# Hand-over of the token-tail partial sums: which engine copies them out of PSUM, where in each loop, and how the tiles are numbered

A Trainium2 kernel in raw Bass, reviewed for correctness before it was run.

## The reference

~~~python
import math
import jax
import jax.numpy as jnp
from jax import lax
import numpy as np
D_MODEL = 2048
BATCH = 1
SEQ = 512
DEPTH = 2
DEC_BATCH = 8
DEC_SEQ = 1
PAST_LEN = 512
PAGE_SIZE = 128
N_META = 16
NORM_EPS = 1e-6
POOL_WIDTH = D_MODEL // 2
POOL_WINDOWS = (2, 4, 8, 16)
POOL_GROUP = POOL_WIDTH // len(POOL_WINDOWS)
POOL_CTX = max(POOL_WINDOWS) - 1
ATTN_WIDTH = D_MODEL // 2
DA_HEADS = 8
DA_VDIM = ATTN_WIDTH // DA_HEADS
DA_QKDIM = DA_VDIM // 2
DA_SCALE = DA_QKDIM ** -0.5
ROT_DIM = DA_QKDIM // 4
ROPE_THETA = 500000.0
LAMBDA_INIT = 0.8 - 0.6 * math.exp(-0.3 * 0)
Q_BLOCK = 128
EVEN_SPLITS = [POOL_WIDTH, 2 * POOL_WIDTH, 2 * POOL_WIDTH + ATTN_WIDTH,
               2 * POOL_WIDTH + 2 * ATTN_WIDTH, 2 * POOL_WIDTH + 3 * ATTN_WIDTH]
EVEN_IN = 2 * POOL_WIDTH + 4 * ATTN_WIDTH
GLA_HEADS = 4
GLA_KW = D_MODEL // 2
GLA_VW = D_MODEL
GLA_KDIM = GLA_KW // GLA_HEADS
GLA_VDIM = GLA_VW // GLA_HEADS
GLA_RANK = 16
GLA_TAU = 16.0
GLA_CHUNK = 64
ODD_SPLITS = [GLA_KW, 2 * GLA_KW, 2 * GLA_KW + GLA_VW, 2 * GLA_KW + 2 * GLA_VW]
ODD_IN = 2 * GLA_KW + 2 * GLA_VW + GLA_RANK
kernel_name = 'meta_pool_diffattn_gla_decode_step'
def rms_norm(x, g):
    xf = x.astype(jnp.float32)
    y = xf * lax.rsqrt(jnp.mean(xf * xf, axis=-1, keepdims=True) + NORM_EPS)
    return (y * g.astype(jnp.float32)).astype(x.dtype)
def partial_rope(x, positions):
    half = ROT_DIM // 2
    inv = jnp.power(ROPE_THETA, -jnp.arange(half, dtype=jnp.float32) * 2.0 / ROT_DIM)
    ang = positions.astype(jnp.float32)[:, None] * inv[None, :]
    cos = jnp.cos(ang)[None, :, None, None, :]
    sin = jnp.sin(ang)[None, :, None, None, :]
    xf = x.astype(jnp.float32)
    x1 = xf[..., :half]
    x2 = xf[..., half:ROT_DIM]
    out = jnp.concatenate([x1 * cos - x2 * sin, x2 * cos + x1 * sin, xf[..., ROT_DIM:]], axis=-1)
    return out.astype(x.dtype)
def multiscale_pool(u, prev, positions):
    T = u.shape[1]
    ext = jnp.concatenate([prev.astype(u.dtype), u], axis=1)
    cs = jnp.cumsum(ext.astype(jnp.float32), axis=1)
    cs = jnp.pad(cs, ((0, 0), (1, 0), (0, 0)))
    means = []
    for gi, w in enumerate(POOL_WINDOWS):
        c0, c1 = gi * POOL_GROUP, (gi + 1) * POOL_GROUP
        hi = cs[:, POOL_CTX + 1:POOL_CTX + 1 + T, c0:c1]
        lo = cs[:, POOL_CTX + 1 - w:POOL_CTX + 1 - w + T, c0:c1]
        cnt = jnp.minimum(w, positions + 1).astype(jnp.float32)
        means.append((hi - lo) / cnt[None, :, None])
    mean = jnp.concatenate(means, axis=-1)
    return (mean - u.astype(jnp.float32)).astype(u.dtype), ext[:, -POOL_CTX:]
def diff_attn_prompt(q, k, v, lam):
    B, L = q.shape[0], q.shape[1]
    n_blk = -(-L // Q_BLOCK)
    pad = n_blk * Q_BLOCK - L
    qb = jnp.pad(q, ((0, 0), (0, pad), (0, 0), (0, 0), (0, 0)))
    qb = qb.reshape(B, n_blk, Q_BLOCK, DA_HEADS, 2, DA_QKDIM).transpose(1, 0, 2, 3, 4, 5)
    starts = jnp.arange(n_blk, dtype=jnp.int32) * Q_BLOCK
    key_pos = jnp.arange(L, dtype=jnp.int32)
    def block(args):
        q_blk, start = args
        q_pos = start + jnp.arange(Q_BLOCK, dtype=jnp.int32)
        s = jnp.einsum('bqhmd,bkhmd->bhmqk', q_blk, k).astype(jnp.float32) * DA_SCALE
        s = jnp.where(key_pos[None, :] <= q_pos[:, None], s, -jnp.inf)
        p = jax.nn.softmax(s, axis=-1)
        pd = p[:, :, 0] - lam * p[:, :, 1]
        return jnp.einsum('bhqk,bkhe->bqhe', pd.astype(v.dtype), v)
    o = lax.map(block, (qb, starts))
    return o.transpose(1, 0, 2, 3, 4).reshape(B, n_blk * Q_BLOCK, DA_HEADS, DA_VDIM)[:, :L]
def diff_attn_sample(q, k, v, k_past, v_past, lam):
    S = q.shape[1]
    P = k_past.shape[1]
    s_past = jnp.einsum('bqhmd,bkhmd->bhmqk', q, k_past).astype(jnp.float32)
    s_new = jnp.einsum('bqhmd,bkhmd->bhmqk', q, k).astype(jnp.float32)
    s_new = jnp.where(jnp.tril(jnp.ones((S, S), dtype=bool)), s_new, -jnp.inf)
    p = jax.nn.softmax(jnp.concatenate([s_past, s_new], axis=-1) * DA_SCALE, axis=-1)
    pd = (p[:, :, 0] - lam * p[:, :, 1]).astype(v.dtype)
    return (jnp.einsum('bhqk,bkhe->bqhe', pd[..., :P], v_past)
            + jnp.einsum('bhqk,bkhe->bqhe', pd[..., P:], v))
def even_layer(h, positions, pool_prev, kv_past, pre_g, post_g, w_in, pool_w, pool_scale,
               lq1, lk1, lq2, lk2, subln_g, w_out):
    B, T, _ = h.shape
    z = rms_norm(h, pre_g) @ w_in
    u, pool_gate, q, k, v, attn_gate = jnp.split(z, EVEN_SPLITS, axis=-1)
    d, pool_state = multiscale_pool(u, pool_prev, positions)
    pool_out = jnp.einsum('btgc,gcd->btgd', d.reshape(B, T, len(POOL_WINDOWS), POOL_GROUP), pool_w)
    pool_out = pool_out.reshape(B, T, POOL_WIDTH) * pool_scale
    q = partial_rope(q.reshape(B, T, DA_HEADS, 2, DA_QKDIM), positions)
    k = partial_rope(k.reshape(B, T, DA_HEADS, 2, DA_QKDIM), positions)
    v = v.reshape(B, T, DA_HEADS, DA_VDIM)
    lam = (jnp.exp(jnp.sum(lq1.astype(jnp.float32) * lk1.astype(jnp.float32)))
           - jnp.exp(jnp.sum(lq2.astype(jnp.float32) * lk2.astype(jnp.float32))) + LAMBDA_INIT)
    if kv_past is None:
        o = diff_attn_prompt(q, k, v, lam)
    else:
        o = diff_attn_sample(q, k, v, kv_past[0], kv_past[1], lam)
    o = rms_norm(o, subln_g) * (1.0 - LAMBDA_INIT)
    mix = jnp.concatenate([pool_out * jax.nn.silu(pool_gate),
                           o.reshape(B, T, ATTN_WIDTH) * jax.nn.silu(attn_gate)], axis=-1)
    h = h + rms_norm(mix @ w_out, post_g)
    return h, k.reshape(B, T, DA_HEADS, 2 * DA_QKDIM), v, pool_state
def gla_scan(q, k, v, g, s0, chunk):
    B, T = q.shape[0], q.shape[1]
    n = T // chunk
    def to_chunks(a):
        return a.reshape(B, n, chunk, GLA_HEADS, a.shape[-1]).transpose(1, 0, 3, 2, 4)
    causal = jnp.tril(jnp.ones((chunk, chunk), dtype=bool))[:, :, None]
    def step(state, xs):
        qc, kc, vc, gc = xs
        b = jnp.cumsum(gc, axis=2)
        o_inter = jnp.einsum('bhtd,bhde->bhte', qc * jnp.exp(b), state)
        decay = jnp.exp(jnp.where(causal, b[:, :, :, None, :] - b[:, :, None, :, :], -jnp.inf))
        scores = jnp.einsum('bhtsd,bhsd->bhts', qc[:, :, :, None, :] * decay, kc)
        o = o_inter + jnp.einsum('bhts,bhse->bhte', scores, vc)
        b_last = b[:, :, -1:, :]
        state = (jnp.exp(b_last[:, :, 0, :])[..., None] * state
                 + jnp.einsum('bhsd,bhse->bhde', kc * jnp.exp(b_last - b), vc))
        return state, o
    state, o = lax.scan(step, s0.astype(jnp.float32),
                        (to_chunks(q), to_chunks(k), to_chunks(v), to_chunks(g)))
    o = o.transpose(1, 0, 3, 2, 4).reshape(B, T, GLA_HEADS, GLA_VDIM)
    return o, state
def odd_layer(h, s0, has_meta, pre_g, post_g, w_in, wa2, ba, norm_g, w_out):
    B, T, _ = h.shape
    z = rms_norm(h, pre_g) @ w_in
    q, k, v, gate, lr = jnp.split(z, ODD_SPLITS, axis=-1)
    q = q.reshape(B, T, GLA_HEADS, GLA_KDIM) * (GLA_KDIM ** -0.5)
    k = k.reshape(B, T, GLA_HEADS, GLA_KDIM)
    v = v.reshape(B, T, GLA_HEADS, GLA_VDIM)
    g = jax.nn.log_sigmoid((lr @ wa2 + ba).astype(jnp.float32)) / GLA_TAU
    g = g.reshape(B, T, GLA_HEADS, GLA_KDIM)
    if has_meta:
        o_m, st = gla_scan(q[:, :N_META], k[:, :N_META], v[:, :N_META], g[:, :N_META], s0, N_META)
        o_r, st = gla_scan(q[:, N_META:], k[:, N_META:], v[:, N_META:], g[:, N_META:], st, GLA_CHUNK)
        o = jnp.concatenate([o_m, o_r], axis=1)
    else:
        o, st = gla_scan(q, k, v, g, s0, T)
    o = rms_norm(o.astype(h.dtype), norm_g).reshape(B, T, GLA_VW) * jax.nn.silu(gate)
    h = h + rms_norm(o @ w_out, post_g)
    return h, st
def setup_inputs(seed: int = 0) -> dict:
    key = jax.random.key(seed)
    ks = jax.random.split(key, 32)
    f32 = jnp.float32
    n_pages = PAST_LEN // PAGE_SIZE
    n_used = DEC_BATCH * n_pages
    n_phys = n_used + max(1, n_used // 4)
    nrm = lambda i, shape, s: jax.random.normal(ks[i], shape, f32) * s
    gain = lambda i, n: 1.0 + 0.02 * jax.random.normal(ks[i], (n,), f32)
    page_table = jax.random.permutation(ks[6], n_phys)[:n_used].reshape(DEC_BATCH, n_pages).astype(jnp.int32)
    return {
        'x_prompt': nrm(0, (BATCH, SEQ, D_MODEL), 1.0),
        'x_sample': nrm(1, (DEC_BATCH, DEC_SEQ, D_MODEL), 1.0),
        'cache_k': nrm(2, (n_phys, PAGE_SIZE, DA_HEADS, 2 * DA_QKDIM), 1.0),
        'cache_v': nrm(3, (n_phys, PAGE_SIZE, DA_HEADS, DA_VDIM), 1.0),
        'state_pool': nrm(4, (DEC_BATCH, POOL_CTX, POOL_WIDTH), 1.0),
        'state_gla': nrm(5, (DEC_BATCH, GLA_HEADS, GLA_KDIM, GLA_VDIM), 1.0),
        'page_table': page_table,
        'meta_tokens': nrm(7, (N_META, D_MODEL), 1.0),
        'pre_norm_0': gain(8, D_MODEL),
        'post_norm_0': gain(9, D_MODEL),
        'w_in_0': nrm(10, (D_MODEL, EVEN_IN), D_MODEL ** -0.5),
        'pool_w_0': nrm(11, (len(POOL_WINDOWS), POOL_GROUP, POOL_GROUP), POOL_GROUP ** -0.5),
        'pool_scale_0': gain(12, POOL_WIDTH),
        'lambda_q1_0': nrm(13, (DA_QKDIM,), 0.1),
        'lambda_k1_0': nrm(14, (DA_QKDIM,), 0.1),
        'lambda_q2_0': nrm(15, (DA_QKDIM,), 0.1),
        'lambda_k2_0': nrm(16, (DA_QKDIM,), 0.1),
        'subln_0': gain(17, DA_VDIM),
        'w_out_0': nrm(18, (POOL_WIDTH + ATTN_WIDTH, D_MODEL), (POOL_WIDTH + ATTN_WIDTH) ** -0.5),
        'pre_norm_1': gain(19, D_MODEL),
        'post_norm_1': gain(20, D_MODEL),
        'w_in_1': nrm(21, (D_MODEL, ODD_IN), D_MODEL ** -0.5),
        'gla_wa2_1': nrm(22, (GLA_RANK, GLA_KW), GLA_RANK ** -0.5),
        'gla_ba_1': nrm(23, (GLA_KW,), 0.01),
        'gla_norm_1': gain(24, GLA_VDIM),
        'w_out_1': nrm(25, (GLA_VW, D_MODEL), GLA_VW ** -0.5),
    }
def reference(x_prompt, x_sample, cache_k, cache_v, state_pool, state_gla, page_table, meta_tokens,
              pre_norm_0, post_norm_0, w_in_0, pool_w_0, pool_scale_0, lambda_q1_0, lambda_k1_0,
              lambda_q2_0, lambda_k2_0, subln_0, w_out_0,
              pre_norm_1, post_norm_1, w_in_1, gla_wa2_1, gla_ba_1, gla_norm_1, w_out_1):
    B = x_prompt.shape[0]
    Bd, S = x_sample.shape[0], x_sample.shape[1]
    meta = jnp.broadcast_to(meta_tokens[None].astype(x_prompt.dtype), (B, N_META, D_MODEL))
    h_p = jnp.concatenate([meta, x_prompt], axis=1)
    L = h_p.shape[1]
    pos_p = jnp.arange(L, dtype=jnp.int32)
    pos_s = PAST_LEN + jnp.arange(S, dtype=jnp.int32)
    n_pages = page_table.shape[1]
    k_past = cache_k[page_table].reshape(Bd, n_pages * PAGE_SIZE, DA_HEADS, 2, DA_QKDIM)
    v_past = cache_v[page_table].reshape(Bd, n_pages * PAGE_SIZE, DA_HEADS, DA_VDIM)
    h_s = x_sample
    for layer in range(DEPTH):
        if layer % 2 == 0:
            pool_zero = jnp.zeros((B, POOL_CTX, POOL_WIDTH), h_p.dtype)
            h_p, k_new_p, v_new_p, pool_new_p = even_layer(
                h_p, pos_p, pool_zero, None, pre_norm_0, post_norm_0, w_in_0, pool_w_0, pool_scale_0,
                lambda_q1_0, lambda_k1_0, lambda_q2_0, lambda_k2_0, subln_0, w_out_0)
            h_s, k_new_s, v_new_s, pool_new_s = even_layer(
                h_s, pos_s, state_pool, (k_past, v_past), pre_norm_0, post_norm_0, w_in_0, pool_w_0,
                pool_scale_0, lambda_q1_0, lambda_k1_0, lambda_q2_0, lambda_k2_0, subln_0, w_out_0)
        else:
            s_zero = jnp.zeros((B, GLA_HEADS, GLA_KDIM, GLA_VDIM), jnp.float32)
            h_p, gla_new_p = odd_layer(h_p, s_zero, True, pre_norm_1, post_norm_1, w_in_1,
                                       gla_wa2_1, gla_ba_1, gla_norm_1, w_out_1)
            h_s, gla_new_s = odd_layer(h_s, state_gla, False, pre_norm_1, post_norm_1, w_in_1,
                                       gla_wa2_1, gla_ba_1, gla_norm_1, w_out_1)
    gla_new_p = gla_new_p.astype(state_gla.dtype)
    gla_new_s = gla_new_s.astype(state_gla.dtype)
    return (h_p[:, N_META:], h_s, k_new_p, v_new_p, pool_new_p, gla_new_p,
            k_new_s, v_new_s, pool_new_s, gla_new_s)
_drawn_inputs = setup_inputs
def setup_inputs(seed=0):
    import zlib
    import numpy as np
    out = dict(_drawn_inputs(seed))
    spreads = {}
    factors = {'post_norm_0': 2.733,
     'pool_scale_0': 3.887,
     'subln_0': 4.21,
     'post_norm_1': 4.969,
     'gla_ba_1': 8.0,
     'gla_norm_1': 5.005}
    for name, (base, spread) in spreads.items():
        noise = np.random.default_rng([zlib.crc32(name.encode()), seed]).standard_normal(out[name].shape)
        drawn = base * np.exp(spread * noise) if base else spread * noise
        out[name] = jnp.asarray(drawn.astype(out[name].dtype))
    for name, factor in factors.items():
        out[name] = (out[name] * factor).astype(out[name].dtype)
    return out
~~~

## The kernel before

This version failed with a data race:

~~~text
PsumBankConflict: PSUM bank conflict (core 0): Activation READ(proj1) and the earlier PE WRITE(proj1) both use PSUM bank 3, partitions 0-31, and nothing orders them: the earlier instruction is PE instruction #5263 and engine Activation is only synchronized with PE instructions through #5251. Two engines may not access one 2048-byte PSUM bank within the same 32-partition quadrant at the same time, reads included and whether or not their bytes overlap (here partitions 0-127 on PE and 0-127 on Activation): the bank is one single-ported RAM per partition and the hardware does not arbitrate. On trn2 the NEFF runs to completion and NRT reports TRAINIUM_NC_ERROR_TYPE_PSUM_COLLISION (NRT_EXEC_COMPLETED_WITH_ERR, code 1004), a colliding read can return corrupted data and a colliding Activation or DVE write is mostly dropped; measured for every pairing of a PE write, an Activation read or write and a DVE read or write in one block, clean across quadrants and across banks. Order the two with a semaphore wait, or put them on different banks. (neuron-cc's scheduler fences such pairs, in a pass concourse does not run; Tile serializes the accesses to each PSUM bank.)
Prior Instruction I-11931 :  PE Matmult out=[dt.float32@proj1_set+512:[[1024, 128], [1, 24]]] in=[dt.float32r@xhi_set+8552:[[8576, 128], [1, 24]], dt.float32r@whi_set+3968:[[4096, 128], [1, 128]]] start_tensor_calc=False stop_tensor_calc=True tile_size=(128, 128) tile_position=(0, 0)  update:S[s_tile]++1
[cut]
~~~

Parts that the change does not touch are left out, as marked.

~~~python
from contextlib import ExitStack
import numpy as np
import concourse.bass as bass
from concourse import mybir
F32 = mybir.dt.float32
F32R = mybir.dt.float32r
I32 = mybir.dt.int32
ALU = mybir.AluOpType
ACT = mybir.ActivationFunctionType
AX = mybir.AxisListType
P = 128
D = 2048
KT = D // P
HC = KT // 2
META, SEQ, NB = 16, 512, 8
TP = META + SEQ
T = TP + NB
TH = T // 2
TT = 4
TAIL = TP - TT * P
TB = T - TT * P
EPS = 1e-6
NH, PAIRS = 8, 4
PAGE, NPG = 128, 4
SCALE = 64 ** -0.5
LAM_INIT = 0.2
CTX = 15
GH, GK, GV, RANK, TAU = 4, 256, 512, 16, 16.0
SUB = 32
PRE0, POST0, PRE1, POST1, PSC, BA, GN, SUBG, SUBG8 = 0, 16, 32, 48, 64, 72, 80, 84, 85
C_U, C_PG, C_Q, C_K, C_V, C_AG = (1024 * i for i in range(6))
G_Q, G_K, G_V, G_G, G_LR = 0, 1024, 2048, 4096, 6144
KOFF = [0, 32, 96, 192]
KLEN = 320
PHYS = 40
TILE_ORDER = [0, 4, 1, 2, 3]
SS_COLS = [(0, TP // 2), (TP // 2, TP), (TP, T)]
# ... lines 38 to 49 left out
KB = 4
KEY_FETCH = {12: [0, 1], 13: [2, 3], 16: [4], 17: [5, 6], 18: [7]}
QUERY_FETCH = {14: [0, 1, 2, 3], 16: [4], 17: [5, 6], 18: [7]}
VALUE_FETCH = {19: [0, 1], 20: [2, 3], 23: [4, 5, 6, 7]}
KEY_SUM = {11: [0], 12: [1], 13: [2, 3], 14: [4, 5], 15: [6, 7]}
PAIR_TILES = ["qA", "kA", "qB", "kB", "vA", "gA", "vB", "gB", "u0", "u1", "p0", "p1"]
PAIR_PLAN = {
# ... lines 57 to 63 left out
HEAD_LINKS = 14
PAIR_LINKS_ACT, HEAD_LINKS_ACT = 8, 12
HEAD_TILES = ["v0", "v1", "v2", "v3", "q0", "q1", "k0", "k1", "g0", "g1", "g2", "g3"]
HEAD_PLAN = {
# ... lines 68 to 72 left out
PAIR_OPS = [x for s in range(24) for x in PAIR_PLAN.get(s, "").split()]
HEAD_OPS = [x for s in range(24) for x in HEAD_PLAN.get(s, "").split()]
PAIR_JOBS = [x for x in PAIR_OPS if x not in [f"S{t}{h}" for t in range(5) for h in "AB"]]
HEAD_JOBS = [x for x in HEAD_OPS if x[0] != "B"]
JOBS = {"pair": PAIR_JOBS, "head": HEAD_JOBS}
BY_ACT = {"pair": [j for j in PAIR_JOBS if j[:2] in ("KT", "VT", "SS", "UT", "SN")],
          "head": [j for j in HEAD_JOBS if j[:2] in ("VT", "OC", "SS")]}
BY_DVE = {p: [j for j in JOBS[p] if j not in BY_ACT[p]] for p in JOBS}
ATTN = [f"{t}A" for t in range(5)] + ["0B", "1B", "s"] + [f"{t}B" for t in range(2, 5)]
SCORES = [x for x in ATTN if x != "s"]
N_OUT0 = len(PAIR_TILES) * PAIRS
N_LR = N_OUT0 + KT
N_HEAD = N_LR + 1
N_OUT1 = N_HEAD + len(HEAD_TILES) * GH
FIRST_TILES = (0, N_OUT0, N_OUT1)
def tail_count(n):
    return n + 1 if isinstance(n, int) and n < N_LR else n
def raw_halves_after(n):
    return 1 + (4 if n + 1 == N_LR else 2 if n + 1 in FIRST_TILES else 0)
X_SPLIT = {"in0": 0, "out0": KT, "in1": 2 * KT, "out1": 3 * KT}
X_ORDER = {"in0": list(range(KT)), "out0": [0, 1, 2, 3, 4, 5, 8, 9, 10, 11, 12, 13, 6, 14, 15, 7],
           "in1": list(range(KT)), "out1": list(range(KT))}
def constants():
    ident = np.eye(P)
    causal = np.where(np.arange(P)[None, :] <= np.arange(P)[:, None], 0.0, -1e30)
    rot = np.zeros((P, P))
    rows = np.arange(P) % 64
    for r in range(P):
        if rows[r] < 8:
            rot[r + 8, r] = -1.0
        elif rows[r] < 16:
            rot[r - 8, r] = 1.0
    pos = np.concatenate([np.arange(TP), np.full(NB, 512)]).astype(np.float64)
# ... lines 106 to 120 left out
    both = np.concatenate([ident, np.ones((P, P)), stack], 1)
    first = np.concatenate([causal, rot, cos, sin, tail], 1)
    count = np.stack([1.0 / np.minimum(w, np.arange(16) + 1) for w in (2, 4, 8, 16)]).reshape(1, 64)
    first = np.concatenate([first, np.repeat(count, P, 0)], 1)
    lower = (np.arange(P)[:, None] <= np.arange(P)[None, :]).astype(float)
    fold = (np.arange(P)[:, None] % 32 == np.arange(NB)[None, :]).astype(float)
    lower = np.concatenate([lower, fold], 1)
    return [np.ascontiguousarray(a, dtype=np.float32) for a in (both, first, lower)]
def build(nc, A, O, n_both, n_first, n_second):
    y_prompt, y_sample, k_prompt, v_prompt, pool_prompt, gla_prompt, k_sample, v_sample, pool_sample, gla_sample = O
    ctx = ExitStack()
    with ctx:
        def sb(name, shape, dt=F32, where=ctx):
            return where.enter_context(nc.sbuf_tensor(name, shape, dt))
        def sem(name):
            return ctx.enter_context(nc.semaphore(name))
        h_dram = nc.dram_tensor("h_residual", [2, KT, P, T], F32, kind="Internal").ap()
        q_dram = nc.dram_tensor("q_sample_rows", [PAIRS, NB, 2 * P], F32, kind="Internal").ap()
        sn_dram = nc.dram_tensor("new_key_scores", [PAIRS, NB, 4], F32, kind="Internal").ap()
        vs_dram = nc.dram_tensor("v_sample_rows", [GH, NB, GV], F32, kind="Internal").ap()
# ... lines 141 to 152 left out
        xtail = sb("xtail", [P, KT, TB])
        parts = sb("parts", [P, P])
        ident, ones, stack = both[:, 0:P], both[:, P:2 * P], both[:, 2 * P:2 * P + TB]
        tzf = tz[:].rearrange("p a t -> p (a t)")
        tef = te[:].rearrange("p a t -> p (a t)")
        rstdf = rstd[:].rearrange("p a t -> p (a t)")
        proj = [ctx.enter_context(nc.psum_tensor(f"proj{i}", [P, 2, 512], F32)) for i in range(2)]
        score = ctx.enter_context(nc.psum_tensor("score", [P, 1024], F32))
        scratch = [ctx.enter_context(nc.psum_tensor(f"scratch{i}", [P, 512], F32)) for i in range(2)]
# ... lines 162 to 171 left out
        s_xtail, s_rawread = sem("s_xtail"), sem("s_rawread")
        s_parts, s_pcopy = sem("s_parts"), sem("s_pcopy")
        s_evac = sem("s_evac")
        s_xhi, s_x = sem("s_xhi"), sem("s_x")
# ... lines 176 to 332 left out
        def tile_out(par):
            return proj[par][:].rearrange("p b n -> p (b n)")[:, 0:T].rearrange("p (a t) -> p a t", a=2)
        def parts_of(par):
            return proj[par][:, 1, P:2 * P]
        sq_of = [tzf, tef]
# ... lines 338 to 357 left out
        def _(sp):
# ... lines 359 to 377 left out
            sp.wait_ge(s_cols, 1)
            sp.dma_start(first[:], A["first"]).then_inc(s_c0, 16)
            sp.dma_start(pages[:], A["page_table"].rearrange("b (o n) -> o (b n)", o=1)).then_inc(s_c0, 16)
            for i, name in enumerate(("lambda_q1_0", "lambda_k1_0", "lambda_q2_0", "lambda_k2_0")):
# ... lines 382 to 466 left out
        def _(pool):
# ... lines 468 to 485 left out
            with pool.Fori(0, PAIRS) as g:
                pair(g)
            def out_proj(r, n0, i, par, last=False, narrow=False):
                n, slot = n0 + 2 * i + par, (2 * (n0 + par) + 2) % 4
                if not last:
# ... lines 491 to 520 left out
        def _(act):
            chain = Chain(s_a, act)
            def split(n, kc, par, width=P):
                act.wait_ge(s_raw[kc], n * 16 + 16)
                act.wait_ge(s_tile, n + 1)
                act.activation(whi[:, 2 * par + kc, :, 0:width], wraw[:, kc, :, 0:width], ACT.Copy).then_inc(s_hi, 1)
            def copy_parts(count, par):
                act.wait_ge(s_parts, count)
                act.copy(parts[:], parts_of(par)).then_inc(s_pcopy, 1)
            def square(r, j, k, src, ready=None):
                if not (isinstance(k, int) and r == 1 and k < 2):
# ... lines 532 to 542 left out
            act.wait_ge(s_init, 1)
            act.sem_inc(s_tile, 2)
            act.sem_inc(s_fa, 2)
            for s_credit in (s_kout, s_qk, s_snr, *s_vout, s_uout, exp_done.sem, *s_sout, s_gout):
                act.sem_inc(s_credit, 1)
            squares = [x[:].rearrange("p k t -> p (k t)")[:, a:a + D] for x, a in ((xhi, 0), (xhi, D), (xhi, 2 * D), (xhi, 3 * D), (xlo, 0))]
            for i in range(1, 20, 2):
# ... lines 550 to 578 left out
            def x_hi(stage, a, b):
                for i in range(a, b):
                    k = X_ORDER[stage][i]
                    if i == 0:
                        act.wait_ge(s_tile, (N_OUT0 if stage == "out0" else N_OUT1) + 2)
                        act.wait_ge(*(free_d.at("pair", "PO11", PAIRS - 2) if stage == "out0" else (s_head, GH - 1)))
                    if stage == "out0" and k == 6:
                        act.wait_ge(*free_d.at("pair", "PO01", PAIRS - 1))
                    if stage == "out0" and k == 7:
                        act.wait_ge(*free_d.at("pair", "PO11", PAIRS - 1))
                    if stage == "out0" and k == 14:
                        act.wait_ge(s_mix, 1)
                    if stage == "out1" and k >= 12:
                        act.wait_ge(s_mix, 2 + k - 12)
                    act.activation(xhi[:, k, :], mix[:, k, :], ACT.Copy).then_inc(s_xhi, 1)
            def pair(g, last=False):
# ... lines 595 to 629 left out
                                              bias=small[0:2 * TAIL, 2:3], scale=SCALE, accum_out=small[0:2 * TAIL, 4:5])
                    last.then_inc(exp_done.sem, 1)
                def o_square(hb):
                    act.wait_ge(*free_d.at("pair", f"O{TT}{'AB'[hb]}", g))
                    act.activation(pd[:, 0:TP], oT[:, 0:TP], ACT.Square).then_inc(osq_ready.sem, 1)
                def o_rstd(hb):
                    x, half = "AB"[hb], TP // 2
                    for a in range(2):
                        act.wait_ge(*full.at("pair", f"SS{a}{x}", g))
                        act.activation(pd[:, a * half:(a + 1) * half], bank_of("pair", f"SS{a}{x}")[:, 0:half], ACT.Ln,
                                       scale=1.0 / P, bias=eps).then_inc(s_fa, 1)
                    act.wait_ge(*free_a.at("pair", f"SS1{x}", g))
                    act.activation(pd[:, 0:TP], pd[:, 0:TP], ACT.Exp, scale=-0.5).then_inc(ro_ready.sem, 1)
                for s in range(24):
                    tile = (s + 2) // 2
                    if s % 2 == 0 and s:
                        copy_parts(n0 + s // 2 + 1, (s // 2) % 2)
                    split(n0 + tile, s % 2, tile % 2)
                    if s == 0:
                        copy_parts(n0 + 1, 0)
                    if s == 3:
                        act.wait_ge(*free_d.before("pair", BY_DVE["pair"][0], g))
                        act.dma_start(spool[:], A["state_pool"][:, :, bass.ds(g * 256, 256)].rearrange("b r c -> (b r) c")).then_inc(s_sg, 16)
                        act.dma_start(pw[:], A["pool_w_0"][bass.ds(g, 1)].rearrange("o (c p) d -> p (o c) d", p=P)).then_inc(s_pw, 16)
                    if s == 5: k_rows(0)
                    if s == 9: k_rows(1)
                    if s == 10: v_rows(0)
                    if s == 12: sigmoid("pair", "gA", n0 + 5, g)
                    if s == 14:
                        v_rows(1)
                        o_square(0)
                    if s == 15: o_rstd(0)
                    if s == 16: sigmoid("pair", "gB", n0 + 7, g)
                    if 8 <= s < 13: exps(s - 8, 0)
                    if 16 <= s < 21: exps(s - 16, 1)
# ... lines 665 to 690 left out
                        act.activation(pd[:, 0:TP], pd[:, 0:TP], ACT.Exp, scale=-0.5).then_inc(ro_ready.sem, 1)
                        act.activation(small2[:, 16:32], small2[:, 16:32], ACT.Exp, scale=-0.5).then_inc(ro_ready.sem, 1)
                if last:
                    x_hi("out0", 2, 5)
                sigmoid("pair", "p1", n0 + 11, g)
            with act.Fori(0, PAIRS - 1) as g:
                chain.enter(g, PAIR_LINKS_ACT)
                pair(g)
                chain.leave(PAIRS - 1)
            pair(PAIRS - 1, last=True)
            x_hi("out0", 5, KT)
            for s_out, n in ((s_kout, 32), (s_qk, 96), (s_vout[0], 48), (s_vout[1], 48), (s_uout, 32)):
                act.wait_ge(s_out, n * PAIRS + 1)
            def out_proj(r, n0, i, par, last=False, narrow=False):
                n = n0 + 2 * i + par
                first = par == 0 and isinstance(i, int) and i == 0
                if not first:
                    copy_parts(n0 - (n0 > N_LR) + 2 * i + par + 1, (n0 + par) % 2)
                if not last:
                    for kc in range(2):
                        split(n + 1, kc, (n0 + par + 1) % 2, RANK if narrow else P)
                if first:
                    copy_parts(n0 - (n0 > N_LR) + 1, n0 % 2)
                act.wait_ge(s_tile, n + 3)
                square(r, par, 2 * i + par, tile_out((n0 + par) % 2))
            def out_stage(r, n0, narrow):
                for par in range(2):
                    out_proj(r, n0, 0, par)
                with act.Fori(1, KT // 2 - 1) as i:
                    for par in range(2):
                        out_proj(r, n0, i, par)
                out_proj(r, n0, KT // 2 - 1, 0)
                out_proj(r, n0, KT // 2 - 1, 1, last=not narrow, narrow=narrow)
            def fetch_h(layer):
                act.dma_start(hbuf[:], h_dram[layer].rearrange("k p t -> p k t")).then_inc(s_hld, 16)
            fetch_h(0)
            out_stage(1, N_OUT0, True)
            split(N_HEAD, 0, 1)
# ... lines 729 to 738 left out
            def head(s, last_head=False):
# ... lines 740 to 773 left out
                    act.wait_ge(s_sout[i], 64 * s + (16 * (b // 2) + 1))
                    act.dma_start(sst[i][:], A["state_gla"][b, bass.ds(s, 1)].rearrange("o (j p) v -> p (o j) v", p=P)).then_inc(s_st[i], 16)
                    act.dma_start(vb[i][:], vs_dram[bass.ds(s, 1), b, :].to_broadcast([P, GV])).then_inc(s_vb[i], 16)
                def decay_s(b):
                    i = b % 2
                    act.wait_ge(s_st[i], 64 * s + 16 * (b // 2 + 1))
                    for j in range(2):
                        last = act.activation(sst[i][:, j, :], sst[i][:, j, :], ACT.Copy, scale=eg[:, j, b:b + 1])
                    last.then_inc(s_sdec, 1)
                def store_s(b):
                    i = b % 2
                    act.wait_ge(s_snew, 8 * s + b + 1)
                    act.dma_start(gla_sample[b, bass.ds(s, 1)].rearrange("o (j p) v -> p (o j) v", p=P), sst[i][:]).then_inc(s_sout[i], 16)
                for c in range(24):
                    tile = (c + 2) // 2
                    if c % 2 == 0:
                        copy_parts(n0 + c // 2, (1 + c // 2) % 2)
                    split(n0 + tile, c % 2, (tile + 1) % 2)
                    if c == 2: decay_logs(0)
                    if c == 3: decay_logs(1)
                    if c == 4:
                        act.wait_ge(s_refs, s + 1)
                        act.activation(elast[:], lastr[:], ACT.Exp)
                        act.activation(eg[:], gb[:, :, TP:T], ACT.Exp, scale=1.0 / TAU).then_inc(s_last, 1)
                    if c in (2, 4, 6, 8): v_rows((c - 2) // 2)
                    if c == 9:
                        act.wait_ge(*free_a.at("head", "VT13", s))
                        act.dma_start(vs_dram[bass.ds(s, 1)].rearrange("o b v -> (o b) v"), gv[TAIL:TB, TT, :]).then_inc(s_vs, 16)
                        decays(0)
                    if c == 10:
                        act.wait_ge(s_vs, 16 * s + 16)
                        fetch_s(0)
                        fetch_s(1)
                    if c == 12:
# ... lines 808 to 825 left out
                    if c == 22:
# ... lines 827 to 831 left out
                        last.then_inc(s_gsq, 1)
                if last_head:
                    x_hi("out1", 0, 2)
                act.wait_ge(*free_d.at("head", "SO", s))
# ... lines 836 to 844 left out
                norm_log(1)
                if last_head:
                    x_hi("out1", 2, 5)
                sigmoid("head", "g3", n0 + 11, s)
                if last_head:
                    x_hi("out1", 5, 7)
                norm_log(2)
                act.wait_ge(*free_a.at("head", "SS2", s))
                act.activation(r, r, ACT.Exp, scale=-0.5).then_inc(ro_ready.sem, 1)
            with act.Fori(0, GH - 1) as s:
                chain.enter(s, HEAD_LINKS_ACT)
                head(s)
                chain.leave(GH - 1)
            head(GH - 1, last_head=True)
            x_hi("out1", 7, KT)
            act.wait_ge(s_gout, 16 * GH + 1)
# ... lines 861 to 878 left out
        def _(pe):
# ... lines 880 to 883 left out
            MAIN = slice(0, TT * P)
# ... lines 885 to 888 left out
            def tail_parts(par, kc, weights, start=True, stop=True):
                for k in range(HC):
                    kt, j = kc * HC + k, k % 4
                    last = matmul(parts_of(par)[32 * j:32 * j + TB, :], xtail[:, kt, :], weights[:, k, :],
                                  start=start and kt < 4, stop=stop and kt >= KT - 4)
                return last
            def tail_from_raw(n, par):
                for kc in range(2):
                    pe.wait_ge(s_raw[kc], n * 16 + 16)
                    last = tail_parts(par, kc, wraw[:, kc])
                    if kc == 0:
                        last.then_inc(s_rawread, 1)
                last.then_inc(s_rawread, raw_halves_after(n))
                pe.wait_ge(s_rawread, 2 * n + 3 + raw_halves_after(n))
                pe.sem_inc(s_parts, 1)
            def tail_sum(n, par):
                pe.wait_ge(s_pcopy, tail_count(n) if n < N_LR else n)
                return matmul(proj[par][:, 1, 0:TB], parts[:], stack)
            def chunk(n, par, kc):
                if kc == 0:
                    pe.wait_ge(s_evac, n + 1)
                else:
                    pe.wait_ge(s_evac, n + 2)
                    tail_sum(n, par)
                    if n + 1 not in FIRST_TILES and n + 1 != N_LR:
                        tail_from_raw(n + 1, 1 - par)
                pe.wait_ge(s_lo, 2 * n + kc + 3)
                for k in range(HC):
                    kt = kc * HC + k
                    last = products(proj[par][:, 0, :], 2 * par + kc, k, kt, MAIN, kt == 0, kt == KT - 1)
                    if kc == 0 and k == 1:
                        if n - 1 in FIRST_TILES:
                            tail_sum(n - 1, 1 - par).then_inc(s_tile, 1)
                        if n - 1 in FIRST_TILES or n - 1 == N_HEAD:
                            if n - 1 == N_HEAD:
                                pe.wait_ge(s_xtail, 3)
# ... lines 925 to 927 left out
            def first_tile(n, par, stage):
# ... lines 929 to 936 left out
                for half, weights in enumerate((whi, wlo)):
                    for kc in range(2):
                        last = tail_parts(par, kc, weights[:, 2 * par + kc].bitcast(F32), half == 0, half == 1)
                last.then_inc(s_parts, 1)
            def sum_squares(r):
                pe.wait_ge(s_acc, KT * r - 1)
# ... lines 943 to 948 left out
                pe.wait_ge(s_ss, r + 1)
                pe.sem_inc(s_acc, 1)
            pe.wait_ge(s_const, 16)
            for i in range(20):
# ... lines 953 to 970 left out
            def pair(g):
# ... lines 972 to 982 left out
                def run(op):
                    kind, x = op[:2], op[-1]
                    hb = "AB".find(x)
                    if op[0] == "S" and op[1] in "01234":
                        t = int(op[1])
                        pe.wait_ge(*exp_done.before("pair", f"{t}{x}", g))
                        pe.wait_ge(*rope_ready.at("pair", "k" + x, g))
# ... lines 990 to 1006 left out
                    if kind in ("RQ", "RK"):
                        a = int(op[2])
                        pe.wait_ge(s_c0, 96)
                        pe.wait_ge(s_evac, n0 + 2 * hb + (kind == "RK") + 3)
                        done(matmul(out[:, 0:TH], rot, tz[:, a, :]))
                    elif kind == "KT":
                        if op[2] == "0":
                            pe.wait_ge(*rope_ready.at("pair", "k" + x, g))
# ... lines 1015 to 1019 left out
                        done(last)
                    elif kind == "VT":
                        pe.wait_ge(s_evac, n0 + 4 + 2 * hb + 3)
                        if op[2] == "0":
# ... lines 1024 to 1027 left out
                        done(last)
                    elif kind == "PT":
                        t = int(op[2])
                        pe.wait_ge(*pd_ready.at("pair", f"{t}{x}", g))
                        if t < TT:
# ... lines 1033 to 1038 left out
                        done(last)
                    elif op[0] == "O":
                        t = int(op[1])
                        w = P if t < TT else TAIL
                        pe.wait_ge(*free_d.at("pair", f"PT{t}{x}", g))
# ... lines 1044 to 1048 left out
                        done(last)
                    elif kind == "SS":
                        a, half = int(op[2]), TP // 2
                        pe.wait_ge(*osq_ready.at("pair", x, g))
                        done(matmul(out[:, 0:half], ones, pd[:, a * half:(a + 1) * half]))
                    elif op == "SG":
                        pe.wait_ge(s_sg, g * 16 + 16)
                        r = NB * CTX
                        for j in range(2):
                            last = transpose(out[:, j * r:(j + 1) * r], spool[:, j * P:(j + 1) * P])
                        done(last)
                    elif op == "UT":
                        pe.wait_ge(s_evac, n0 + 9 + 3)
                        for j in range(2):
                            last = transpose(out[0:TB, j * P:(j + 1) * P], ub[:, j, META + TT * P:META + T])
                        done(last)
                    elif op == "ST":
                        pe.wait_ge(s_kred, 8 * g + 8)
                        for k in range(NPG):
                            last = transpose(out[0:4 * NB, k * P:(k + 1) * P], sall[:, k, :])
                        done(last)
                    elif op == "SD":
                        pe.wait_ge(*pd_ready.at("pair", "s", g))
                        for k in range(NPG):
                            matmul(out[:, 16 * k:16 * k + 16], sprob[:, k * P:(k + 1) * P], ssel[0:4 * NB, :])
                        done(matmul(out[:, 64:80], ones[0:4 * NB, :], enew[:]))
                    elif kind == "PO":
                        j, a = int(op[2]), int(op[3])
                        pe.wait_ge(s_d, g + 1)
                        pe.wait_ge(s_pw, g * 16 + 16)
# ... lines 1079 to 1081 left out
                        done(last)
                    elif op[0] == "V":
                        i = int(op[1])
                        if i == 0:
                            pe.wait_ge(*free_d.at("pair", "SD", g))
# ... lines 1087 to 1093 left out
                        done(last)
                    elif op == "W":
                        pe.wait_ge(*free_d.at("pair", "V1", g))
                        for j in range(4):
                            last = transpose(out[:, j * P:(j + 1) * P], vrow[:, j * P:(j + 1) * P])
                        done(last)
                    elif op == "SN":
                        pe.wait_ge(*osq_ready.at("pair", "s", g))
                        done(matmul(out[:, 0:16], ones, small2[:, 0:16]))
                    else:
                        raise ValueError(op)
                for s in range(24):
                    if g == 0 and s < 2:
                        if s == 0:
                            first_tile(n0, 0, "in0")
                            token_rstd()
                    else:
                        chunk(n0 + s // 2, (s // 2) % 2, s % 2)
                    for op in PAIR_PLAN.get(s, "").split():
                        run(op)
            for g in range(PAIRS):
                pair(g)
            def out_proj(n0, stage):
                first_tile(n0, n0 % 2, stage)
                for n in range(n0 + 1, n0 + KT):
                    for kc in range(2):
                        chunk(n, n % 2, kc)
            out_proj(N_OUT0, "out0")
            sum_squares(1)
            pe.sem_inc(s_parts, 1)
            pe.wait_ge(s_rstd, 2)
            pe.wait_ge(s_evac, N_HEAD + 1)
            pe.wait_ge(*free_a.before("head", BY_ACT["head"][0], 0))
            pe.wait_ge(*free_d.before("head", BY_DVE["head"][0], 0))
            pe.wait_ge(s_lo, 2 * N_LR + 4)
            for k in range(KT):
                pe.wait_ge(s_sq, KT + k + 1)
                for a in range(2):
                    last = matmul(score2[:, a, 0:TH], ones, (tz, te)[k % 2][:, a, :], start=k == 0, stop=k == KT - 1)
                last.then_inc(s_acc, 1)
                pe.wait_ge(s_x, X_SPLIT["in1"] + k + 1)
                w = (k // HC, k % HC)
                for a in range(2):
                    x, out = slice(a * TH, (a + 1) * TH), scratch[a][0:RANK, 0:TH]
                    matmul(out, wlo[:, w[0], w[1], 0:RANK], xhi[:, k, x], start=k == 0, stop=False)
# ... lines 1139 to 1148 left out
            pe.wait_ge(s_acc, 2 * KT)
            pe.sem_inc(s_ss, 1)
            def head(s):
                n0 = N_HEAD + 12 * s
# ... lines 1153 to 1162 left out
                def run(op):
                    kind = op[:2]
                    if op[0] == "B":
                        b = int(op[1])
                        pe.wait_ge(s_snew, 8 * s + b + 2)
                        for j in range(2):
# ... lines 1169 to 1175 left out
                    if op[0] == "G":
                        j, a = int(op[1]), int(op[2])
                        pe.wait_ge(s_lr, 2)
                        pe.wait_ge(s_wa2, s * 16 + 16)
                        done(matmul(out[:, 0:TH], wa2[:, j * P:(j + 1) * P], lrT[:, a * TH:(a + 1) * TH]))
                    elif kind == "VT":
                        j = int(op[3])
                        pe.wait_ge(s_evac, n0 + j + 3)
                        if op[2] == "0":
# ... lines 1185 to 1188 left out
                        done(last)
                    elif kind == "SK":
                        c = int(op[2])
                        pe.wait_ge(*fac_ready.at("head", str(c), s))
                        for i in range(4 if c < TT else 1):
# ... lines 1194 to 1200 left out
                        done(last)
                    elif kind == "OC":
                        c = int(op[2])
                        w = P if c < TT else TAIL
                        pe.wait_ge(*free_d.at("head", f"SK{c}", s))
# ... lines 1206 to 1215 left out
                        done(last)
                    elif kind == "SU":
                        c, j = int(op[2]), int(op[3])
                        w = P if c < TT else TAIL
                        done(matmul(out[:, 0:GV], kd[0:w, j * P:(j + 1) * P], gv[0:w, c, :]))
                    elif op == "SO":
                        pe.wait_ge(s_srow, s + 1)
                        for v in range(4):
                            last = matmul(out[:, v * NB:(v + 1) * NB], srow[:, v * P:(v + 1) * P], fold)
                        done(last)
                    elif kind == "SS":
                        lo_t, hi_t = SS_COLS[int(op[2])]
                        if op == "SS2":
                            pe.wait_ge(s_gadd2, 2 * s + 2)
# ... lines 1230 to 1234 left out
                for c in range(2 if s == 0 else 0, 24):
                    chunk(n0 + c // 2, (1 + c // 2) % 2, c % 2)
                    for op in (HEAD_PLAN.get(1, "") + " " if s == 0 and c == 2 else "").split() + HEAD_PLAN.get(c, "").split():
                        run(op)
            for s in range(GH):
# ... lines 1240 to 1242 left out
            def token_sums(src, start):
                for tt in range(TT + 1):
                    w = P if tt < TT else TB
                    last = matmul(score[0:w, tt:tt + 1], src[:, tt * P:tt * P + w], ones[:, 0:1], start=start and tt == 0, stop=not start)
                return last
            def turned(bank, i, src):
# ... lines 1249 to 1275 left out
        def _(dve):
# ... lines 1277 to 1286 left out
            def x_lo(stage, a, b, scale_col=None):
                for i in range(a, b):
                    k = X_ORDER[stage][i]
                    dve.wait_ge(s_xhi, X_SPLIT[stage] + i + 1)
                    if scale_col is None:
                        dve.tensor_tensor(xlo[:, k, :], mix[:, k, :], xhi[:, k, :].bitcast(F32), ALU.subtract).then_inc(s_x, 1)
                    else:
                        dve.scalar_tensor_tensor(out=xlo[:, k, :], in0=mix[:, k, :], scalar=cols[:, scale_col + k:scale_col + k + 1],
                                                 in1=xhi[:, k, :].bitcast(F32), op0=ALU.mult, op1=ALU.subtract).then_inc(s_x, 1)
            def x_tail(gain=None):
                src = mix[:, :, TT * P:T]
                if gain is None:
                    dve.tensor_copy(xtail[:], src).then_inc(s_xtail, 1)
                else:
                    dve.tensor_tensor(xtail[:], src, cols[:, gain:gain + KT][:, :, None].to_broadcast([P, KT, TB]), ALU.mult).then_inc(s_xtail, 1)
            dve.sem_inc(s_evac, 2)
            dve.sem_inc(s_rawread, 4)
            dve.sem_inc(s_fd, 2)
            dve.memset(stat[:, 1:], 1.0)
            link(dve.memset(stat[:, 0:1], EPS))
            dve.sem_inc(s_init, 1)
            for i in list(range(0, 12, 2)) + list(range(12, 20)):
                tt, kq = TILE_ORDER[i // 4], i % 4
                w = P if tt < TT else TB
                dve.wait_ge(s_xt, i + 1)
                dve.tensor_copy(mix[:, 4 * kq:4 * kq + 4, tt * P:tt * P + w],
                                banks[i % 8].rearrange("p (k t) -> p k t", k=4)[:, :, 0:w]).then_inc(s_xd, 1)
                if i == 4:
                    dve.wait_ge(s_v, 1)
                    link(dve.tensor_copy(cols[:, 0:85], banks[7][:, 0:85]))
                    dve.tensor_scalar(cols[:, SUBG8:SUBG8 + 1], cols[:, SUBG:SUBG + 1], 1.0 - LAM_INIT, None, ALU.mult).then_inc(s_cols, 1)
# ... lines 1318 to 1321 left out
            dve.tensor_reduce(lam[:, 4:6], lam4[:, 0:3:2, :], AX.X, ALU.add).then_inc(s_lam, 1)
            dve.wait_ge(s_tok, 6)
            for tt in range(TT + 1):
                w = P if tt < TT else TB
                last = dve.tensor_scalar(tzf[:, tt * P:tt * P + w], ident[:, 0:w], stat[:, 8 + tt:9 + tt], None, ALU.mult)
            last.then_inc(s_diag, 1)
            x_lo("in0", 12, KT, PRE0)
            dve.wait_ge(s_xa, 6)
            dve.memset(parts_of(0), 0.0)
            dve.memset(parts_of(1), 0.0)
            x_tail(PRE0)
            dve.tensor_copy(maskr[:, 0, :], ident)
            dve.tensor_copy(maskr[:, 1, :], causal).then_inc(s_maskr, 1)
            dve.wait_ge(s_ss, 1)
            dve.tensor_copy(rstd[:], score2[:, :, 0:TH]).then_inc(s_rstd, 1)
            dve.memset(qblk[:], 0.0)
            dve.memset(pds[:], 0.0)
            dve.memset(ub[:, :, 0:META], 0.0)
            dve.wait_ge(s_lam, 2)
            link(dve.tensor_tensor(lam[:, 0:1], lam[:, 6:7], lam[:, 7:8], ALU.subtract))
            link(dve.tensor_scalar(lam[:, 1:2], lam[:, 0:1], LAM_INIT, -1.0, ALU.add, ALU.mult))
            dve.scalar_tensor_tensor(out=lam[:, 2:3], in0=tmap[:, 1:2], scalar=lam[:, 1:2], in1=tmap[:, 0:1], op0=ALU.mult, op1=ALU.add)
            dve.scalar_tensor_tensor(out=lam[:, 3:4], in0=smap[:, 1:2], scalar=lam[:, 1:2], in1=smap[:, 0:1], op0=ALU.mult, op1=ALU.add)
            link(dve.memset(lam[:, 0:1], 1.0))
            dve.wait_ge(s_rstd, 1)
            def pair(g):
                n0 = 12 * g
                os = small[:, 32:48]
                def gate(name, dst):
                    dve.wait_ge(*sigmoid_ready.at("pair", name, g))
                    link(dve.tensor_tensor(dst, tzf, tef, ALU.mult))
# ... lines 1353 to 1594 left out
            link(dve.memset(qd[:], 0.0))
            dve.wait_ge(s_tile, N_LR + 3)
            for a in range(2):
                dve.tensor_tensor(lrT[:, a * TH:(a + 1) * TH], scratch[a][0:RANK, 0:TH], rstd[0:RANK, a, :], ALU.mult).then_inc(s_lr, 1)
            dve.wait_ge(s_c1, 16)
            dve.wait_ge(s_hst, 16 + 16 * KT)
            def head(s, last_head=False):
                n0 = N_HEAD + 12 * s
                def two(buf, j):
# ... lines 1604 to 1680 left out
                for c in range(24):
                    tile, done_tile = c // 2, c % 2 == 1
                    kind = HEAD_TILES[tile]
                    if done_tile:
# ... lines 1685 to 1687 left out
                        else:
                            if kind in ("v1", "v2", "v3"):
                                dve.wait_ge(*full.at("head", f"VT1{int(kind[1]) - 1}", s))
                            if kind == "g0":
                                dve.wait_ge(*full.at("head", "VT13", s))
# ... lines 1693 to 1775 left out
_INS = ["x_prompt", "x_sample", "cache_k", "cache_v", "state_pool", "state_gla", "page_table", "meta_tokens",
# ... lines 1777 to 1779 left out
_OUTS = [(1, SEQ, D), (NB, 1, D), (1, TP, NH, P), (1, TP, NH, P), (1, CTX, 1024), (1, GH, GK, GV),
         (NB, 1, NH, P), (NB, 1, NH, P), (NB, CTX, 1024), (NB, GH, GK, GV)]
def kernel(**inputs):
# ... lines 1783 to 1788 left out
    for name, a in [(n, inputs[n]) for n in _INS] + list(zip(("both", "first", "lower"), tables)):
        a = _np.ascontiguousarray(a)
        arrays[f"in_{name}"] = a
        aps[name] = nc.dram_tensor(f"in_{name}", a.shape, mybir.dt.from_np(a.dtype), kind="ExternalInput").ap()
    outs = [nc.dram_tensor(f"out_{i}", s, F32, kind="ExternalOutput").ap() for i, s in enumerate(_OUTS)]
# ... lines 1794 to 1797 left out
~~~

## The change

The change removes the placeholder step that kept the tail-copy numbering aligned across the low-rank tile and the first head tile, so that ScalarE no longer reads `proj[1]` while TensorE writes it. Tiles after `N_LR` are renumbered to `n - 1`. In the pair and head loops, and in the output stages from the third tile on, each copy of `parts_of` moves to just after the second weight split of the same tile, so the partial sums are in SBUF well before `tail_sum` needs them. VectorE copies the very first tile through `first_parts()`, which leaves ScalarE a uniform loop.

~~~diff
--- before.py
+++ after.py
@@ -85,9 +85,9 @@
 N_HEAD = N_LR + 1
 N_OUT1 = N_HEAD + len(HEAD_TILES) * GH
 FIRST_TILES = (0, N_OUT0, N_OUT1)
 def tail_count(n):
-    return n + 1 if isinstance(n, int) and n < N_LR else n
+    return n + 1 if n < N_LR else n - 1
 def raw_halves_after(n):
     return 1 + (4 if n + 1 == N_LR else 2 if n + 1 in FIRST_TILES else 0)
 X_SPLIT = {"in0": 0, "out0": KT, "in1": 2 * KT, "out1": 3 * KT}
 X_ORDER = {"in0": list(range(KT)), "out0": [0, 1, 2, 3, 4, 5, 8, 9, 10, 11, 12, 13, 6, 14, 15, 7],
@@ -641,13 +641,11 @@
                     act.wait_ge(*free_a.at("pair", f"SS1{x}", g))
                     act.activation(pd[:, 0:TP], pd[:, 0:TP], ACT.Exp, scale=-0.5).then_inc(ro_ready.sem, 1)
                 for s in range(24):
                     tile = (s + 2) // 2
-                    if s % 2 == 0 and s:
-                        copy_parts(n0 + s // 2 + 1, (s // 2) % 2)
                     split(n0 + tile, s % 2, tile % 2)
-                    if s == 0:
-                        copy_parts(n0 + 1, 0)
+                    if s % 2 and not (last and s == 23):
+                        copy_parts(n0 + tile + 1, tile % 2)
                     if s == 3:
                         act.wait_ge(*free_d.before("pair", BY_DVE["pair"][0], g))
                         act.dma_start(spool[:], A["state_pool"][:, :, bass.ds(g * 256, 256)].rearrange("b r c -> (b r) c")).then_inc(s_sg, 16)
                         act.dma_start(pw[:], A["pool_w_0"][bass.ds(g, 1)].rearrange("o (c p) d -> p (o c) d", p=P)).then_inc(s_pw, 16)
@@ -702,16 +700,19 @@
             for s_out, n in ((s_kout, 32), (s_qk, 96), (s_vout[0], 48), (s_vout[1], 48), (s_uout, 32)):
                 act.wait_ge(s_out, n * PAIRS + 1)
             def out_proj(r, n0, i, par, last=False, narrow=False):
                 n = n0 + 2 * i + par
-                first = par == 0 and isinstance(i, int) and i == 0
-                if not first:
-                    copy_parts(n0 - (n0 > N_LR) + 2 * i + par + 1, (n0 + par) % 2)
+                k = par if isinstance(i, int) and i == 0 else None
+                count = n0 + 1 if n0 < N_LR else n0 - 1
+                if k == 1:
+                    copy_parts(count + 1, (n0 + 1) % 2)
                 if not last:
                     for kc in range(2):
                         split(n + 1, kc, (n0 + par + 1) % 2, RANK if narrow else P)
-                if first:
-                    copy_parts(n0 - (n0 > N_LR) + 1, n0 % 2)
+                if k == 0:
+                    copy_parts(count, n0 % 2)
+                elif not (last or narrow):
+                    copy_parts(2 * i + (count + par + 1), (n0 + par + 1) % 2)
                 act.wait_ge(s_tile, n + 3)
                 square(r, par, 2 * i + par, tile_out((n0 + par) % 2))
             def out_stage(r, n0, narrow):
                 for par in range(2):
@@ -785,11 +786,11 @@
                     act.wait_ge(s_snew, 8 * s + b + 1)
                     act.dma_start(gla_sample[b, bass.ds(s, 1)].rearrange("o (j p) v -> p (o j) v", p=P), sst[i][:]).then_inc(s_sout[i], 16)
                 for c in range(24):
                     tile = (c + 2) // 2
-                    if c % 2 == 0:
-                        copy_parts(n0 + c // 2, (1 + c // 2) % 2)
                     split(n0 + tile, c % 2, (tile + 1) % 2)
+                    if c % 2 and not (last_head and c == 23):
+                        copy_parts(n0 + tile - 1, (tile + 1) % 2)
                     if c == 2: decay_logs(0)
                     if c == 3: decay_logs(1)
                     if c == 4:
                         act.wait_ge(s_refs, s + 1)
@@ -901,9 +902,9 @@
                 last.then_inc(s_rawread, raw_halves_after(n))
                 pe.wait_ge(s_rawread, 2 * n + 3 + raw_halves_after(n))
                 pe.sem_inc(s_parts, 1)
             def tail_sum(n, par):
-                pe.wait_ge(s_pcopy, tail_count(n) if n < N_LR else n)
+                pe.wait_ge(s_pcopy, tail_count(n))
                 return matmul(proj[par][:, 1, 0:TB], parts[:], stack)
             def chunk(n, par, kc):
                 if kc == 0:
                     pe.wait_ge(s_evac, n + 1)
@@ -1119,9 +1120,8 @@
                     for kc in range(2):
                         chunk(n, n % 2, kc)
             out_proj(N_OUT0, "out0")
             sum_squares(1)
-            pe.sem_inc(s_parts, 1)
             pe.wait_ge(s_rstd, 2)
             pe.wait_ge(s_evac, N_HEAD + 1)
             pe.wait_ge(*free_a.before("head", BY_ACT["head"][0], 0))
             pe.wait_ge(*free_d.before("head", BY_DVE["head"][0], 0))
@@ -1298,8 +1298,11 @@
                 if gain is None:
                     dve.tensor_copy(xtail[:], src).then_inc(s_xtail, 1)
                 else:
                     dve.tensor_tensor(xtail[:], src, cols[:, gain:gain + KT][:, :, None].to_broadcast([P, KT, TB]), ALU.mult).then_inc(s_xtail, 1)
+            def first_parts():
+                dve.wait_ge(s_parts, 1)
+                dve.tensor_copy(parts[:], parts_of(0)).then_inc(s_pcopy, 1)
             dve.sem_inc(s_evac, 2)
             dve.sem_inc(s_rawread, 4)
             dve.sem_inc(s_fd, 2)
             dve.memset(stat[:, 1:], 1.0)
@@ -1333,8 +1336,9 @@
             dve.tensor_copy(maskr[:, 0, :], ident)
             dve.tensor_copy(maskr[:, 1, :], causal).then_inc(s_maskr, 1)
             dve.wait_ge(s_ss, 1)
             dve.tensor_copy(rstd[:], score2[:, :, 0:TH]).then_inc(s_rstd, 1)
+            first_parts()
             dve.memset(qblk[:], 0.0)
             dve.memset(pds[:], 0.0)
             dve.memset(ub[:, :, 0:META], 0.0)
             dve.wait_ge(s_lam, 2)
~~~

## The check

The check is the build for the chip, then a run in the instruction-level simulator with its race detector on. The run must end, and the outputs must be finite and agree with the reference within bounds. The ways it can end:

A. it passes
B. a data race: two accesses to the same memory (SBUF, PSUM or DRAM) that nothing orders, a PSUM bank conflict among them
C. a semaphore race: a wait that different increments can meet, or an increment or clear that is not ordered with a wait and can change what the wait sees
D. deadlock or hang: instructions wait on each other for ever, whether the build finds the cycle, the simulator stops, or the run times out
E. NaN or inf turns up in an output or on the way
F. wrong values: finite, but they differ from the reference by more than the check allows
G. a read of memory that was never written or still holds another tile's data, or an access out of bounds
H. the build refuses the kernel: no space, an operand or instruction that the hardware rules do not allow, or a check of the builder such as low-precision accumulation
I. the chip stops the program with an error

## The review, before the run

**Numbering.** The sizes give `N_OUT0` = 48, `N_LR` = 64, `N_HEAD` = 65 and `N_OUT1` = 113.
- Tiles 0..63 raise `s_parts` to 64. Tiles 64 and 65 use no parts, so tile 66 raises it to 65 = n − 1, which matches `tail_count`.
- Pair: at odd `s`, `copy_parts(n0 + tile + 1, tile % 2)` covers tiles n0+1..n0+12 with counts n0+2..n0+13. The last pair skips `s == 23`, which would be tile 48.
- out0: 49 at k=0, then 50 and 51 at k=1. The loop gives 2i+50 and 2i+51, and i=7 gives 64 for tile 63. The narrow call copies nothing.
- Head: `n0 + tile - 1` gives 65 for tile 66 (parity 0) and 111 for tile 112.
- out1: 112, 113, 114 and so on up to 127 for tile 128. Parities match `n % 2` throughout.
- `s_pcopy` totals 1 (VectorE) + 63 (ScalarE) = 64 before the head. The counts agree.

**The reported conflict.** The old head copy at `c == 0` met the placeholder increment and read `proj[1]` during tile 65's tail matmuls. Both the copy and the increment are gone. The first head copy now waits for `s_parts` ≥ 65, raised by tile 66's tail in `proj[0]`.

**`parts` in SBUF.** The copy of tile n+1 waits on an increment that follows `tail_sum(n)` in TensorE order, after a wait on a later matmul's completion. The write is therefore ordered after the read. VectorE's write for tile 0 precedes ScalarE's for tile 1 through `tail_sum(0)`.

**Two writers of `s_pcopy`.** ScalarE's first increment needs `s_parts` ≥ 2. TensorE reaches that only after waiting for VectorE's increment, so no wait can be met by the wrong one.

**`first_parts`.** `first_tile` precedes `token_rstd()` on TensorE, so waiting for `s_ss` and then `s_parts` adds no cycle. `x_tail` is issued earlier on VectorE. The unwritten rows 24..31 of each quadrant come from the `parts_of` memsets.

**PSUM banks.** The Trainium skill's page "PSUM — Partial Sum Buffer" makes any two engines on one bank and quadrant an error, reads included.
- After tile n+1's raw tail, TensorE writes only bank 0 of either `proj` until `tail_sum(n+1)`, which waits for the copy.
- From the second tile of each output projection on, the copy of n+1 now precedes `square` of tile n. `s_pcopy` therefore no longer orders that square before tile n+2's tail in the same bank.
- The order must come from `s_evac >= n + 2` in `chunk(n+1, …, 1)`'s terms, meaning tile n is evacuated. ScalarE's square waits on `s_tile` and not on `s_evac`, so VectorE's evacuation should have to follow the square. The previous run went through out0 without a conflict between those two reads. The evacuation line itself is not shown.

**Deadlock, the least trusted place.** ScalarE's work at odd step s now waits for TensorE to begin chunk s, hence to finish the plan of even step s−1.
- Any operation in an even plan step that needs ScalarE's next odd step would close a cycle. Candidates are a bank freed by `k_rows(1)` at 9, by `o_rstd(0)` at 15, or by the final norm block late in the loop.
- Same-step needs are safe. For example, the copy at ScalarE step 9 needs only the start of chunk 9.
- The raw-weight wait is met once the preceding `split` passes. The evacuation wait concerns a tile finished two steps earlier.
- The gates `gA` and `gB` sit at even steps (12, 16), which fits. `PAIR_PLAN` and `HEAD_PLAN` are hidden, so this stays a residual risk.
- In the output stages ScalarE already waited for the whole of chunk n at the same point, so nothing stronger is asked there.
- Head 0, step 1 keeps its old order: two splits, then the copy.

**Other.** `tail_count` sees only Python integers, because TensorE's loops are unrolled. The arithmetic of the values is unchanged, and the copy stays fp32 to fp32.

A 0.65, B 0.10, C 0.03, D 0.15, E 0.01, F 0.03, G 0.01, H 0.015, I 0.005

Forecast: A

## The result

The version deadlocked.

~~~text
DeadlockException: Deadlock detected!
simulate(): machine quiescent with 40 timeline(s) still parked — deadlock:
  core 0 I-17540: parked on DeviceAcquire { device: Engine { engine: PE, component: WAIT_STAGE }, role: OTHER, parts: DeviceParts { mask: 65535, mode: 0 } }
  core 0 I-17540: parked on SemWait { wait: SyncWait { sync_type: semaphore, id: 112, ant_name: Some("s_raw0"), wait_mode: sem_ge_imm, wait_value: Some(2080), wait_reg: None }, receive_overhead_ns: 29 }
  core 0 I-17541: parked on DeviceAcquire { device: Engine { engine: PE, component: WAIT_STAGE }, role: OTHER, parts: DeviceParts { mask: 65535, mode: 0 } }
  core 0 I-17542: parked on DeviceAcquire { device: Engine { engine: PE, component: WAIT_STAGE }, role: OTHER, parts: DeviceParts { mask: 65535, mode: 0 } }
  core 0 I-17543: parked on DeviceAcquire { device: Engine { engine: PE, component: WAIT_STAGE }, role: OTHER, parts: DeviceParts { mask: 65535, mode: 0 } }
  core 0 I-17544: parked on DeviceAcquire { device: Engine { engine: PE, component: WAIT_STAGE }, role: OTHER, parts: DeviceParts { mask: 65535, mode: 0 } }
  core 0 I-17545: parked on DeviceAcquire { device: Engine { engine: PE, component: WAIT_STAGE }, role: OTHER, parts: DeviceParts { mask: 65535, mode: 0 } }
  core 0 I-17546: parked on DeviceAcquire { device: Engine { engine: PE, component: WAIT_STAGE }, role: OTHER, parts: DeviceParts { mask: 65535, mode: 0 } }
  core 0 I-17547: parked on DeviceAcquire { device: Engine { engine: PE, component: WAIT_STAGE }, role: OTHER, parts: DeviceParts { mask: 65535, mode: 0 } }
  core 0 I-17549: parked on DeviceAcquire { device: Engine { engine: PE, component: ISSUE_QUEUE }, role: OTHER, parts: DeviceParts { mask: 65535, mode: 0 } }
  core 0 I-20553: parked on SemWait { wait: SyncWait { sync_type: semaphore, id: 96, ant_name: Some("barrier_Pool_Activation_PE_DVE_SP_gather"), wait_mode: sem_ge_imm, wait_value: Some(4), wait_reg: None }, receive_overhead_ns: 8 }
  core 0 I-21006: parked on SemWait { wait: SyncWait { sync_type: semaphore, id: 124, ant_name: Some("s_sq"), wait_mode: sem_ge_reg, wait_value: None, wait_reg: Some("DVE_tmp_20457") }, receive_overhead_ns: 11 }
  core 0 I-2888: parked on SemWait { wait: SyncWait { sync_type: semaphore, id: 137, ant_name: Some("s_res"), wait_mode: sem_ge_imm, wait_value: Some(1), wait_reg: None }, receive_overhead_ns: 0 }
  core 0 I-5295: parked on SemWait { wait: SyncWait { sync_type: semaphore, id: 116, ant_name: Some("s_tile"), wait_mode: sem_ge_imm, wait_value: Some(131), wait_reg: None }, receive_overhead_ns: 4 }
[cut]
~~~

## The repair

A later version passed the same check. Against the failing version:

~~~diff
--- before.py
+++ after.py
@@ -905,19 +905,19 @@
             def tail_sum(n, par):
                 pe.wait_ge(s_pcopy, tail_count(n))
                 return matmul(proj[par][:, 1, 0:TB], parts[:], stack)
             def chunk(n, par, kc):
                 if kc == 0:
                     pe.wait_ge(s_evac, n + 1)
                 else:
                     pe.wait_ge(s_evac, n + 2)
                     tail_sum(n, par)
-                    if n + 1 not in FIRST_TILES and n + 1 != N_LR:
+                    if n + 1 not in FIRST_TILES + (N_LR, N_OUT1 + KT):
                         tail_from_raw(n + 1, 1 - par)
                 pe.wait_ge(s_lo, 2 * n + kc + 3)
                 for k in range(HC):
                     kt = kc * HC + k
                     last = products(proj[par][:, 0, :], 2 * par + kc, k, kt, MAIN, kt == 0, kt == KT - 1)
                     if kc == 0 and k == 1:
                         if n - 1 in FIRST_TILES:
                             tail_sum(n - 1, 1 - par).then_inc(s_tile, 1)
                         if n - 1 in FIRST_TILES or n - 1 == N_HEAD:
~~~

## Why

**The fault.** TensorE runs the ahead-of-time tail for a tile that does not exist. In `chunk`, the second half of tile n also starts the tail of tile n+1:

`if n + 1 not in FIRST_TILES and n + 1 != N_LR:`
`    tail_from_raw(n + 1, 1 - par)`

The constants give `N_OUT0` = 48, `N_LR` = 64, `N_HEAD` = 65 and `N_OUT1` = 65 + 12·4 = 113. `out_proj` loops `for n in range(n0 + 1, n0 + KT)`, so the last output tile is 113 + 15 = 128. At n = 128 and kc = 1, n + 1 is 129. That is not in (0, 48, 113) and is not 64, so `tail_from_raw(129, 1)` is issued.

**The message.** The first wait inside is `pe.wait_ge(s_raw[kc], n * 16 + 16)` with kc = 0: 129·16 + 16 = 2080. The tool shows exactly `s_raw0` with `wait_value: Some(2080)`, parked in TensorE's wait stage, with later TensorE entries queued behind it. The waits in `split` and `tail_from_raw` imply 16 per half per tile, so tiles 0 to 128 bring 129·16 = 2064. ScalarE makes no `split` for tile 129, because the final `out_proj` call has `last` set. The loader's lines are not printed, but the message shows that 2080 never comes.

**Order.** In TensorE's program the sequence for `chunk(128, 0, 1)` is:
1. the `s_evac` wait and `tail_sum(128, 0)`;
2. `tail_from_raw(129, 1)`;
3. the `s_lo` wait and the second half of tile 128's products.

Completion of tile 128 comes after step 2. `s_tile` is seeded with 2 and gains one per tile, so tile 128 would bring it to 131. ScalarE's last `act.wait_ge(s_tile, n + 3)` is 128 + 3 = 131, which fits the printed waiter I-5295, although the message does not name its engine. In ScalarE's code the square follows that wait. A VectorE register wait on `s_sq` (`DVE_tmp_20457`) is also parked, which fits waiting for that square. The root is not a cycle. It is one wait without a producer. The later TensorE entries and the `s_tile` waiter stand behind it, and the `s_sq` waiter fits that too.

**Where it came from.** The change did not write it: the guard is printed in the kernel before, the change's diff does not touch it, and the repair's diff shows it still standing in the failing version. The earlier version stopped at a ScalarE read that conflicted with a TensorE tail matmul into `proj1`, width 24, near the first head tile, long before tile 128. Moving the copies and renumbering let the run go on until this call was reached. That the old version would have hung here too is not run.

**The repair.** The one changed line, `if n + 1 not in FIRST_TILES + (N_LR, N_OUT1 + KT):`, adds 113 + 16 = 129 to the skipped tiles. `N_LR` is the old condition rewritten. TensorE then goes from `tail_sum(128, 0)` straight to the remaining products, and `s_tile` can reach 131. This is a cure: the removed work had no weights of its own to read, and ScalarE's last copy is for tile 128, with count 127, so nothing printed needs a further `s_parts`. The copy positions, `tail_count` and `first_parts` stay as they were, and the later version passed with them.

**Not settled.** The printed lines do not show who owns the barrier waiter and the `s_res` waiter, nor what lies in the cut part of the list.

## On a chip

Yes, it would hang on a chip as well: TensorE waits for a semaphore value that nothing raises, and the execute would end in a timeout. This rests on the code's arithmetic, on the simulator's message that 2080 never came, and on the Trainium skill's page "Debugging Trainium Hangs", which lists unsatisfiable semaphore waits as a cause of kernel-level hangs; no chip run is shown.

## The review in hindsight

The step that fell short is "The raw-weight wait is met once the preceding `split` passes." It holds for a tile that has a weight load and a `split`, as in the pair loop it was written for, but no step checked that every tile whose tail TensorE runs ahead has both. Tile 129, at the end of the sequence, has no `split`. The review itself counted ScalarE's copies "up to 127 for tile 128", so it knew 128 was the last tile, but it did not ask what `chunk(128, 0, 1)` does with n + 1 = 129. Three printed lines point to the answer before any run, given that the unprinted loader stops at the last tile: the range end `n0 + KT`, the guard that names only `FIRST_TILES` and `N_LR`, and the wait `n * 16 + 16`, which becomes 2080 against 2064. The `not (last or narrow)` on ScalarE's side was a hint, since TensorE's guard matches `narrow` through `N_LR` but has no counterpart of `last`.

The review gave deadlock 0.15 and called it the least trusted place, but put the danger in the hidden plans of the pair and head loops and said of the output stages that "nothing stronger is asked there". It used the previous run as evidence for out0. It did not draw the other conclusion from that run: it stopped near the head, so it gave no evidence about the last output stage.

## What to carry to other kernels

Where one engine works one tile ahead, put the last index into the look-ahead call and check that the tile it names has a load, a split and a consumer. Compare the end conditions on every engine: where one side has a guard for the last tile, look for its counterpart on the other. When the previous version failed part-way, that run gives no evidence for the code after that point, so review it as new even if the change does not touch it.
